# A change to a kernel

A Trainium2 kernel in Tile for eight cores. Each change is traced through the code before it is run; then its result is given, and at the end why.

## The inputs

From the reference program:

~~~python
D_MODEL = 1024
BATCH = 1
SEQ = 1024
DEPTH = 2
RMS_EPS = 1e-5
CONV_WIDTH = 4
MLSTM_HEADS = 4
MLSTM_DH = D_MODEL // (2 * MLSTM_HEADS)
MLSTM_W = MLSTM_HEADS * MLSTM_DH
MLSTM_CHUNK = 64
DIFF_HEADS = 4
DIFF_DH = D_MODEL // (4 * DIFF_HEADS)
DIFF_DV = 2 * DIFF_DH
DIFF_QK_W = DIFF_HEADS * DIFF_DH
DIFF_W = DIFF_HEADS * DIFF_DV
Q_BLOCK = 128
AB_SPLITS = (2 * MLSTM_W, MLSTM_W, MLSTM_W, MLSTM_HEADS, MLSTM_HEADS,
             2 * DIFF_QK_W, 2 * DIFF_QK_W, DIFF_W)
AB_IN = sum(AB_SPLITS)
AB_OUT_IN = MLSTM_W + DIFF_W
SSM_INNER = 2 * D_MODEL
SSM_HEADDIM = 64
SSM_HEADS = SSM_INNER // SSM_HEADDIM
SSM_STATE = 128
SSM_GROUPS = 8
SSM_HPG = SSM_HEADS // SSM_GROUPS
SSM_CONV_CH = SSM_INNER + 2 * SSM_GROUPS * SSM_STATE
SSM_IN = SSM_INNER + SSM_CONV_CH + SSM_HEADS
SSM_CHUNK = 64
D_FF = 4 * D_MODEL
kernel_name = "hybrid_mlstm_diffattn_mamba2"
~~~

The reference program's inputs, by name, type and shape, before any split over the cores:

~~~text
x: bfloat16 [1, 1024, 1024]
norm_mix_g: bfloat16 [2, 1024]
norm_mlp_g: bfloat16 [2, 1024]
ab_w_in: bfloat16 [1, 1024, 3592]
ab_conv_w: bfloat16 [1, 4, 1024]
ab_conv_b: bfloat16 [1, 1024]
ab_i_bias: bfloat16 [1, 4]
ab_f_bias: bfloat16 [1, 4]
ab_mnorm_g: bfloat16 [1, 512]
ab_lam_q1: bfloat16 [1, 64]
ab_lam_k1: bfloat16 [1, 64]
ab_lam_q2: bfloat16 [1, 64]
ab_lam_k2: bfloat16 [1, 64]
ab_dnorm_g: bfloat16 [1, 512]
ab_w_out: bfloat16 [1, 1024, 1024]
ssm_w_in: bfloat16 [1, 1024, 6176]
ssm_conv_w: bfloat16 [1, 4, 4096]
ssm_conv_b: bfloat16 [1, 4096]
ssm_dt_bias: bfloat16 [1, 32]
ssm_a_log: bfloat16 [1, 32]
ssm_d: bfloat16 [1, 32]
ssm_norm_g: bfloat16 [1, 2048]
ssm_w_out: bfloat16 [1, 2048, 1024]
mlp_w1: bfloat16 [2, 1024, 4096]
mlp_w2: bfloat16 [2, 4096, 1024]
final_g: bfloat16 [1024]
~~~

## The kernel

This version passes the check below. Parts that the changes do not touch are left out, as marked.

~~~python
import math
import ml_dtypes
import numpy as np
from concourse import bass, mybir
P = 128
BF = mybir.dt.bfloat16
F32 = mybir.dt.float32
A = mybir.ActivationFunctionType
O = mybir.AluOpType
AX = mybir.AxisListType
D = 1024
HT = 512
EPS = 1e-5
# ... lines 14 to 21 left out
def _tables():
    i = np.arange(P)
    ident = np.eye(P)
# ... lines 25 to 28 left out
    square = np.concatenate([ident, upper, lower_strict, future, ones], axis=1)
    alibi = np.zeros((8, 2, D))
    pos = np.arange(D)
# ... lines 32 to 36 left out
R_MQ, R_MK, R_MBQ, R_MBK, R_MG, R_DG = 0, 4, 8, 9, 10, 11
# ... lines 38 to 40 left out
class Net:
    def __init__(self, tc, ins, outs):
        self.tc, self.nc, self.ins, self.out = tc, tc.nc, ins, outs[0]
    def ps(self, dtype=F32, free=512):
        return self.psum.tile([P, free], dtype, name="ps", tag="ps", bufs=self.banks[0])
    def pj(self, dtype=F32, free=512):
        return self.psum.tile([P, free], dtype, name="pj", tag="pj", bufs=self.banks[1])
    def mm(self, out, lhsT, rhs, start, stop):
        return self.nc.tensor.matmul(out, lhsT, rhs, start=start, stop=stop)
    def pn(self):
        return self.psum.tile([P, 512], F32, name="pn", tag="pn", bufs=self.banks[2])
    def banked(self, name, ps, pj, pn=0):
        self.banks = (ps, pj, pn)
        return self.tc.tile_pool(name=name, bufs=1, space=bass.MemoryType.PSUM, reuse_waits="tile")
    def after(self, inst, prev, sync=False):
# ... lines 56 to 58 left out
        get = lambda i: getattr(i, "ins", i)
        self.tc.add_manual_dep(
            get(inst), get(prev).name, mybir.DependencyInfo(kind, mybir.DependencyReason.DATA),
# ... lines 62 to 66 left out
        nc.scalar.activation(out, out, A.Ln, bias=self.one)
    def load_inputs(self):
        nc, ins, cst = self.nc, self.ins, self.cst
        pid = self.pid
        h4 = pid % 4
        sq_np, al_np = _tables()
        sq = cst.tile([P, 5 * P], BF, name="sq")
# ... lines 74 to 79 left out
        for i in range(4):
            t = self.wk.tile([P, D], BF, name=f"xa{i}", tag=f"pb{i % 2}", bufs=2)
            nc.sync.dma_start(out=t[:], in_=ins["x"][0, P * i:P * i + P, :])
            self.xa.append(t)
        self.xo = self.mx.tile([P, D], BF, name="xo")
        for half in range(2):
            nc.sync.dma_start(
                out=self.xo[64 * half:64 * half + 64, :],
                in_=ins["x"][0, bass.ds(pid * 64 + HT * half, 64), :],
            )
        self.ident, self.upper, self.lstrict, self.future, self.ones = (
            sq[:, P * j:P * (j + 1)] for j in range(5)
        )
        late = cst.tile([P, P], BF, name="late")
        nc.gpsimd.memset(late[:], 0.0)
        hs = bass.ds(h4 * P, P)
        self.small = small = cst.tile([P, 24], BF, name="small")
# ... lines 97 to 100 left out
        base = pid * P + (pid // 4) * 1544
# ... lines 102 to 114 left out
        s.dma_start(out=early[R_MG:R_MG + 1, :], in_=ins["ab_mnorm_g"][0:1, hs])
        s.dma_start(out=early[R_DG:R_DG + 1, :], in_=ins["ab_dnorm_g"][0:1, hs])
        s.dma_start(out=early[R_GM0:R_GM0 + 8, :], in_=ins["norm_mlp_g"][0, :].rearrange("(r c) -> r c", c=P))
        self.early = early
        self.raw = [self.mx.tile([P, 3 + D], BF, name=f"raw{j}") for j in range(2)]
        self.qk = [self.mx.tile([P, D], BF, name=f"qk{j}") for j in range(2)]
        self.QA = [self.qk[0], self.raw[0]]
        self.KA = [self.qk[1], self.raw[1]]
        alibi = nc.inline_tensor(al_np.reshape(16, D), name="tab_alibi")
        for m in range(2):
            s.dma_start(out=self.KA[m][64:66, 0:D], in_=alibi[bass.ds(pid * 2, 2), :])
# ... lines 126 to 132 left out
    def late_loads(self):
        nc, ins, late, pid, s = self.nc, self.ins, self.late, self.pid, self.nc.sync
        self.gate_t = self.cst.tile([1, 8], BF, name="gate")
# ... lines 136 to 148 left out
        offs = [pid * 256, pid * 256 + P, pid * P + 2048, pid * P + 3072]
# ... lines 150 to 152 left out
        for t in range(2):
            row(R_SG + t, ins["ssm_norm_g"][0:1, bass.ds(pid * 256 + P * t, P)])
        bcast(8, ins["ssm_dt_bias"][0:1, bass.ds(pid * 4, 4)], 4)
        bcast(12, ins["ssm_a_log"][0:1, bass.ds(pid * 4, 4)], 4)
        bcast(16, ins["ssm_d"][0:1, bass.ds(pid * 4, 4)], 4)
# ... lines 158 to 166 left out
    def load_w1(self, l):
        self.w1[l] = self.cst.tile([P, 8, 512], BF, name="w1", tag="w1")
# ... lines 169 to 171 left out
    def load_spill(self):
        nc, w2, src = self.nc, self.w2[1], self.ins["mlp_w2"][1]
        wx = self.sp.tile([P, 6, D], BF, name="wx", tag="wss")
        fl = lambda t: t[:].rearrange("p a b -> p (a b)")
        e0, e1 = (t[:].rearrange("p k r t -> p (k r t)") for t in self.evA)
        spots = [e0[:, D * j:D * j + D] for j in range(4)]
        spots += [(fl(self.mrecv[0]), fl(self.mrecv[1])), (fl(self.xres[0]), fl(self.xres[1]))]
        spots += [wx[:, j, :] for j in range(6)] + [e1[:, D * j:D * j + D] for j in range(4)]
# ... lines 180 to 189 left out
    def load_ring(self, src, n, first=0):
        out = []
        for k in range(first, first + n):
            t = self.wpool.tile([P, D], BF, name="wr", tag="wr")
# ... lines 194 to 196 left out
    def prep(self):
        nc, cst, wk = self.nc, self.cst, self.wk
        self.epsc = cst.tile([P, 4], F32, name="epsc")
        nc.vector.memset(self.epsc[:, 0:1], EPS)
# ... lines 201 to 204 left out
        self.neghalf = cst.tile([P, 4], F32, name="neghalf")
        nc.gpsimd.memset(self.neghalf[:], -0.5)
        self.one_row = cst.tile([P, HT], BF, name="one_row")
        nc.gpsimd.memset(self.one_row[:], 1.0)
        pw = self.pj()
        for _ in range(3):
            self.mm(pw[:], self.ident, self.one_row[:], True, True)
        gcol = cst.tile([P, 8], F32, name="gcol")
# ... lines 213 to 215 left out
        xns = self.xa + [wk.tile([P, D], BF, name="xn", tag="dT", bufs=2)]
        st = cst.tile([P, 5, 2], F32, name="st0")
        jk = wk.tile([P, D], BF, name="jkx", tag="dT", bufs=2)
        pts = {}
        def stat(i):
            nc.scalar.activation(jk[:], xs[i][:], A.Square, accum_out=st[:, i, 0:1])
            nc.scalar.activation(st[:, i, 1:2], st[:, i, 0:1], A.Ln, scale=1.0 / D, bias=self.eps)
            nc.scalar.activation(st[:, i, 1:2], st[:, i, 1:2], A.Exp, scale=-0.5)
        def scale(i):
            nc.vector.tensor_scalar(xns[i][:], xs[i][:], st[:, i, 1:2], None, op0=O.mult)
        def turn(i):
            pts[i] = pt = self.ps(BF, D)
            for k in range(8):
                nc.tensor.transpose(pt[:, P * k:P * k + P], xns[i][:, P * k:P * k + P], self.ident)
        def evac(i):
            p3 = pts[i][:].rearrange("p (k t) -> p k t", k=8)
            if i < 4:
# ... lines 233 to 236 left out
                for k in range(n, 8):
                    nc.scalar.activation(h0a[:, k, P * i:P * i + P], p3[:, k, :], A.Copy, scale=gcol[:, k:k + 1])
# ... lines 239 to 242 left out
        scale(0)
        stat(1)
        turn(0)
        pg = self.ps(BF, D)
        nc.tensor.transpose(pg[:, 0:8], self.gx[:], self.ident[0:8, 0:8])
        nc.vector.tensor_copy(gcol[:], pg[:, 0:8])
        scale(1)
# ... lines 250 to 252 left out
        scale(2)
# ... lines 254 to 256 left out
        scale(4)
# ... lines 258 to 260 left out
        scale(3)
# ... lines 262 to 266 left out
        for m in range(2):
            nc.gpsimd.memset(self.QA[m][64:66, 0:D], -0.125)
        self.f_upper = cst.tile([P, P], F32, name="f_upper")
        nc.gpsimd.tensor_copy(self.f_upper[:], self.upper)
        self.f_ones = cst.tile([P, P], F32, name="f_ones")
        nc.gpsimd.tensor_copy(self.f_ones[:], self.ones)
        self.f_ident = cst.tile([P, P], F32, name="f_ident")
        nc.gpsimd.tensor_copy(self.f_ident[:], self.ident)
        self.f_lstrict = cst.tile([P, P], F32, name="f_lstrict")
        nc.gpsimd.tensor_copy(self.f_lstrict[:], self.lstrict)
        self.ecols = cst.tile([P, 20], F32, name="ecols")
        self.xres = [cst.tile([P, 8, 64], BF, name=f"xr0_{h}") for h in range(2)]
        self.late_loads()
    def early_cols(self):
        nc = self.nc
        pr = self.pj(BF, D)
        nc.tensor.transpose(pr[:, 0:20], self.early[:], self.ident[0:20, 0:20])
        nc.vector.tensor_copy(self.ecols[:], pr[:, 0:20])
    def own_rows(self):
        nc = self.nc
        px = self.pj(BF, D)
        for k in range(8):
            nc.tensor.transpose(px[:, P * k:P * k + P], self.xo[:, P * k:P * k + P], self.ident)
        p3 = px[:].rearrange("p (k t) -> p k t", k=8)
        for h in range(2):
            nc.scalar.copy(self.xres[h][:], p3[:, :, 64 * h:64 * h + 64])
    def late_prep(self):
        nc = self.nc
        pr = self.ps(BF, D)
        nc.tensor.transpose(pr[:, 0:P], self.late[:], self.ident)
        self.lcols = self.cst.tile([P, P], F32, name="lcols")
        nc.vector.tensor_copy(self.lcols[:], pr[:, 0:P])
    def col(self, r):
        return self.ecols[:, r:r + 1] if r < L0 else self.lcols[:, r - L0:r - L0 + 1]
    def scale_w1(self, l, ks, eng):
        for k in ks:
            eng.tensor_scalar(
                self.w1[l][:, k, :], self.w1[l][:, k, :],
                self.col((R_GM0, R_GM1)[l] + k), None, op0=O.mult)
# ... lines 306 to 319 left out
    def project(self, ev, wt, c0):
        ps = self.pj()
# ... lines 322 to 324 left out
    def gate_cols(self):
        nc = self.nc
        h4 = self.pid % 4
# ... lines 328 to 336 left out
    def mlstm_setup2(self):
        nc, pool = self.nc, self.mx
        h4 = self.pid % 4
# ... lines 340 to 343 left out
        for j in range(10):
            nc.vector.tensor_scalar(self.mdiag[:, j, :], self.ident, self.col(R_MQ + j), None, op0=O.mult)
    def m_values(self, hf, st, b):
        nc, wk = self.nc, self.wk
# ... lines 348 to 351 left out
        pv = self.pn() if hf == 0 and b == 3 else self.pj()
# ... lines 353 to 357 left out
        nc.scalar.copy(st["og", hf][:, b, :], pv[:, 128:256])
    def s8(self, st, name):
        st[name] = self.wk.tile([P, 8], F32, name=name, tag=f"{name}8")
# ... lines 361 to 375 left out
        nc, wk = self.nc, self.wk
# ... lines 377 to 382 left out
        for hf in range(2):
# ... lines 384 to 392 left out
        init = 0.0 if hf == 0 else self.Mb[0][:, 511:512]
        nc.vector.tensor_tensor_scan(self.Mb[hf][:], pU[:], self.zero.broadcast_to([P, HT]), init,
                                     op0=O.max, op1=O.max)
    def m_diag(self, hf, st):
        nc, wk = self.nc, self.wk
        u = self.u[:, 4 * hf:4 * hf + 4]
        dd = wk.tile([P, 4, P], F32, name="dd", tag="du", bufs=2)
        Mb3 = self.Mb[hf][:].rearrange("p (b t) -> p b t", b=4)
        nc.vector.tensor_tensor(dd[:], Mb3, u.unsqueeze(2).broadcast_to([P, 4, P]), op=O.subtract)
        nc.vector.tensor_scalar(dd[:], dd[:], 0.0, None, op0=O.max)
        st["ed", hf] = ed = wk.tile([P, 4, P], BF, name="ed", tag=f"ed{hf}")
        nc.scalar.activation(ed[:], dd[:], A.Exp, scale=-1.0, bias=self.lnsc)
    def m_mask(self, hf, st):
        ed = st["ed", hf]
        self.nc.gpsimd.tensor_tensor(ed[:], ed[:], self.upper.unsqueeze(1).broadcast_to([P, 4, P]), op=O.mult)
    def m_last(self, hf, st):
        nc = self.nc
        if "md" not in st:
            self.s8(st, "md")
        md = st["md"]
        for b in range(4):
            junk = self.wk.tile([P, P], BF, name="jkf", tag="jkf", bufs=2)
            nc.vector.scalar_tensor_tensor(junk[:], self.Mb[hf][:, P * b:P * b + P], 1.0, self.f_ident[:],
                                           op0=O.mult, op1=O.mult, accum_out=md[:, 4 * hf + b:4 * hf + b + 1])
    def m_gate4(self, hf, st):
        nc = self.nc
        if "ng" not in st:
            self.s8(st, "ng")
        sl = slice(4 * hf, 4 * hf + 4)
        ng = st["ng"][:, sl]
        nc.vector.tensor_tensor(ng, st["F"][:, sl], st["md"][:, sl], op=O.add)
        nc.vector.tensor_scalar(ng, ng, -1.0, 40.0, op0=O.mult, op1=O.min)
        nc.scalar.activation(ng, ng, A.Exp, scale=2.0)
    def m_sig(self, hf, st):
        nc = self.nc
        og = st["og", hf]
        st["go", hf] = go = self.wk.tile([P, 4, P], BF, name="go", tag=f"go{hf}")
        nc.scalar.activation(og[:], og[:], A.Tanh, scale=0.5)
        nc.gpsimd.tensor_scalar(go[:], og[:], 0.5, 0.5, op0=O.mult, op1=O.add)
    def m_proj(self, hf, qi):
        t0 = HT * hf
        ps = self.project(self.h0[hf], self.wab, P * qi)
        self.nc.scalar.copy(self.raw[qi][:, 3 + t0:3 + t0 + HT], ps[:])
    def m_conv(self, hf, qi):
        nc = self.nc
        t0 = HT * hf
        pc = self.pj()
        for j in range(4):
            self.mm(pc[:], self.mdiag[:, 4 * qi + j, :], self.raw[qi][:, t0 + j:t0 + j + HT], j == 0, False)
        self.mm(pc[:], self.mdiag[:, 8 + qi, :], self.one_row[:], False, True)
        th = self.wk.tile([P, HT], F32, name="th", tag="th", bufs=2)
        nc.scalar.activation(th[:], pc[:], A.Tanh, scale=0.5)
        nc.vector.scalar_tensor_tensor(self.qk[qi][:, t0:t0 + HT], th[:], 1.0, pc[:], op0=O.add, op1=O.mult)
    def m_exp(self, hf, st, js):
        nc, wk = self.nc, self.wk
        for j in js:
# ... lines 449 to 455 stand in the diff
        nc, wk = self.nc, self.wk
        t0 = HT * hf
        jb = j - 4 * hf
        c0 = max(jb, 0) * P
        e0 = max(jb + 1, 0) * P
        pS = self.ps()
        self.mm(pS[:, c0:HT], self.qk[1][:, P * j:P * j + P], self.qk[0][:, t0 + c0:t0 + HT], True, True)
        if j % 2 == 0:
            st["ptp"] = wk.tile([P, 2, HT], BF, name="ptp", tag=f"pb{j // 2 % 2}", bufs=2)
        pt = st["ptp"][:, j % 2, :]
        if e0 < HT:
            nc.vector.tensor_tensor(pt[:, e0:HT], pS[:, e0:HT], st["E", hf, j][:, e0:HT], op=O.mult)
        if jb >= 0:
            nc.vector.tensor_tensor(pt[:, c0:e0], pS[:, c0:e0], st["ed", hf][:, jb, :], op=O.mult)
        st.setdefault(("PT", hf), []).append(pt)
    def m_pv(self, hf, st):
        nc, wk = self.nc, self.wk
        nb = 4 * hf
        st["pN", hf] = pN = [self.pn(), self.pn()]
        ss = wk.tile([P, 4], F32, name="ss", tag=f"ss{hf}")
        junk = wk.tile([P, P], BF, name="jk", tag="jk")
        st["m", hf] = m = wk.tile([P, 4], F32, name="m", tag=f"m{hf}")
        for i in range(2):
            for b in (2 * i, 2 * i + 1):
                dst = pN[i][:, 129 * (b % 2):129 * (b % 2) + 129]
                for j in range(nb + b + 1):
                    self.mm(dst, st["PT", hf][j][:, P * b:P * b + P], self.vext[:, j, :], j == 0, j == nb + b)
            den = pN[i][:, 0:258].rearrange("p (b c) -> p b c", c=129)[:, :, 128]
            for c in (2 * i, 2 * i + 1):
                nc.scalar.activation(junk[:], pN[i][:, 129 * (c % 2):129 * (c % 2) + 128], A.Square,
                                     accum_out=ss[:, c:c + 1])
            mi = m[:, 2 * i:2 * i + 2]
            nc.scalar.activation(mi, den, A.Square)
            nc.vector.tensor_tensor(mi, mi, st["ng"][:, nb + 2 * i:nb + 2 * i + 2], op=O.max)
            nc.vector.scalar_tensor_tensor(mi, mi, EPS * P, ss[:, 2 * i:2 * i + 2], op0=O.mult, op1=O.add)
            yield
# ... lines 492 to 499 stand in the diff
            nc.scalar.activation(mi, mi, A.Exp, scale=-0.5)
            for b in g:
                src = st["pN", hf][b // 2][:, 129 * (b % 2):129 * (b % 2) + 128]
# ... lines 503 to 508 stand in the diff
            nc.scalar.activation(self.mo[hf][:, sl], pT[:, sl], A.Copy, scale=self.col(R_MG))
    def mlstm_arm(self):
        st = {}
        st["G"] = self.wk.tile([P, 2, 8], F32, name="G", tag="G8")
        self.mlstm_setup()
# ... lines 514 to 519 stand in the diff
        self.m_gate1(st)
        self.m_proj(0, 0)
        self.nc.scalar.preload_act_table_set(EXP_SET)
        self.m_gate2(st)
        self.own_rows()
        self.m_proj(0, 1)
        self.m_sig(0, st)
        self.m_sig(1, st)
        self.m_gate3(0, st)
        self.m_conv(0, 0)
        self.m_diag(0, st)
        self.m_mask(0, st)
        self.m_exp(0, st, range(4))
        self.m_gate3(1, st)
        self.m_conv(0, 1)
        self.m_exp(1, st, range(2))
        self.m_proj(1, 0)
        for j in range(3):
            self.m_score(0, st, j)
        self.m_exp(1, st, range(2, 4))
        self.m_proj(1, 1)
        self.m_score(0, st, 3)
        self.m_diag(1, st)
        self.m_mask(1, st)
        self.m_last(0, st)
        self.m_conv(1, 0)
        self.m_last(1, st)
        self.m_conv(1, 1)
        self.m_exp(1, st, range(4, 8))
        self.m_gate4(0, st)
        self.m_gate4(1, st)
        self.m_score(1, st, 0)
        self.m_score(1, st, 1)
        for _ in self.m_pv(0, st):
            pass
        self.nc.scalar.preload_act_table_set(LN_SET)
        self.m_score(1, st, 2)
        self.m_score(1, st, 3)
        mo = self.m_out(0, st, (range(4),))
        next(mo)
        self.m_score(1, st, 4)
        self.m_score(1, st, 5)
        for _ in mo:
            pass
        pv, mo = self.m_pv(1, st), self.m_out(1, st)
        next(pv)
        self.m_score(1, st, 6)
        self.m_score(1, st, 7)
        next(mo)
        next(pv)
        next(mo)
        for _ in mo:
            pass
    def diff_lam(self):
        nc, pool = self.nc, self.mx
        pr = pool.tile([P, 2, 64], F32, name="lampr")
# ... lines 576 to 583 left out
    def d_proj(self, hf, qi):
        nc = self.nc
        t0 = HT * hf
        dst = (self.QA, self.KA)[qi]
        ps = self.project(self.h0[hf], self.wab, P * qi)
        k = -0.125 if qi == 0 else 1.0
        nc.scalar.activation(dst[0][0:64, t0:t0 + HT], ps[0:64, :], A.Copy, scale=k)
        nc.vector.tensor_scalar(dst[1][0:64, t0:t0 + HT], ps[64:128, :], k, None, op0=O.mult)
    def d_values(self, hf):
        ev = self.h0[hf]
        nb = 4 * hf
        for i in range(2):
            pv = self.pj()
# ... lines 597 to 601 left out
            self.nc.scalar.copy(self.vext[:, nb + 2 * i:nb + 2 * i + 2, 0:128],
                                pv[:, 0:256].rearrange("p (b e) -> p b e", b=2))
            yield
    def d_mm(self, st, g, m):
        nc, wk = self.nc, self.wk
        ps = self.psum.tile([P, D], F32, name="sc", tag="sc", bufs=2)
        nm = wk.tile([P, 2], F32, name="nm", tag="nm", bufs=4)
        o = 0
        for i, blk in enumerate(g):
            nk = (blk + 1) * P
            for c in range(0, nk, HT):
                n = min(HT, nk - c)
                last = c + n == nk
                self.mm(ps[:, o + c:o + c + n], self.QA[m][0:66, P * blk:P * blk + P],
                        self.KA[m][0:66, c:c + n], True, not last)
                if last:
                    self.mm(ps[:, o + nk - P:o + nk], self.ident, self.future, False, True)
            nc.vector.tensor_reduce(nm[:, i:i + 1], ps[:, o:o + nk], axis=AX.X, op=O.min)
            o += nk
        st["sc", g, m] = ps, nm
    def d_exp(self, st, g, m):
        nc, wk = self.nc, self.wk
        ps, nm = st["sc", g, m]
        pb = wk.tile([P, D], BF, name=f"pb{m}", tag=f"pb{m}", bufs=2)
        l1 = wk.tile([P, 2], F32, name="l", tag="l", bufs=4) if m else None
        o = 0
        for i, blk in enumerate(g):
            nk = (blk + 1) * P
            l = l1[:, i:i + 1] if m else st["l0"][:, blk:blk + 1]
            nc.scalar.activation(pb[:, o:o + nk], ps[:, o:o + nk], A.Exp, scale=-1.0, bias=nm[:, i:i + 1],
                                 accum_out=l)
            o += nk
        st["P", g, m] = pb
        st["l1", g] = l1
    def d_coef(self, st, g):
        nc, wk = self.nc, self.wk
        n = len(g)
        b0 = min(g)
        rl = wk.tile([P, 2], F32, name="rl", tag="rl", bufs=2)
        nc.vector.reciprocal(rl[:, 0:n], st["l1", g][:, 0:n])
        cc = wk.tile([P, 2], F32, name="cc", tag="cc", bufs=2)
        nc.vector.tensor_scalar(cc[:, 0:n], st["l0"][:, b0:b0 + n], self.nlam[:], None, op0=O.mult)
        for i, blk in enumerate(g):
            st["dg", blk] = dg = wk.tile([P, P], BF, name="dg", tag="dg", bufs=2)
            nc.vector.tensor_scalar(dg[:], self.ident, cc[:, blk - b0:blk - b0 + 1], rl[:, i:i + 1],
                                    op0=O.mult, op1=O.mult)
    def d_turn_mm(self, st, g):
        P0, P1 = st["P", g, 0], st["P", g, 1]
        tiles = []
        o = 0
        for blk in g:
            tiles += [(blk, o + P * j) for j in range(blk + 1)]
            o += (blk + 1) * P
        pds = []
        for c in range(0, len(tiles), 4):
            pd = self.pj()
            for i, (blk, a) in enumerate(tiles[c:c + 4]):
                sl = slice(a, a + P)
                self.mm(pd[:, P * i:P * i + P], P0[:, sl], self.ident, True, False)
                self.mm(pd[:, P * i:P * i + P], P1[:, sl], st["dg", blk][:], False, True)
            pds.append((pd, P * c, P * len(tiles[c:c + 4])))
        st["pd", g] = pds
    def d_turn_copy(self, st, g):
        nc, wk = self.nc, self.wk
        dT = wk.tile([P, D], BF, name="dT", tag="dT", bufs=2)
        for gi, (pd, c, n) in enumerate(st["pd", g]):
            if gi == 0:
                nc.scalar.copy(dT[:, c:c + n], pd[:, 0:n])
# ... lines 670 to 676 stand in the diff
        for i, blk in enumerate(g):
            for j in range(blk + 1):
                self.mm(pN[:, P * i:P * i + P], st["dT", g][:, o:o + P], self.vext[:, j, 0:128], j == 0, j == blk)
                o += P
# ... lines 681 to 694 stand in the diff
        nc.vector.tensor_tensor(q, q, st["ss"][:, a:b], op=O.add)
        nc.scalar.activation(q, q, A.Ln, scale=1.0 / P)
        nc.scalar.activation(q, q, A.Exp, scale=-0.5)
    def d_hm(self, st, hm, blks):
        for blk in blks:
            self.nc.vector.tensor_scalar(hm[:, blk % 4, :], st["hr", blk], st["q"][:, blk:blk + 1], 1.0 - LAM_INIT,
                                         op0=O.mult, op1=O.mult)
    def d_send(self, hf, hm):
        nc = self.nc
        pT = self.pj(BF, D)
        for b in range(4):
            nc.tensor.transpose(pT[:, P * b:P * b + P], hm[:, b, :], self.ident)
        nc.scalar.activation(self.mo[hf], pT[:, 0:HT], A.Copy, scale=self.col(R_DG))
    def diff_arm(self):
        wk = self.wk
        st = {}
        st["l0"] = wk.tile([P, 8], F32, name="l0a", tag="l0a")
        st["ss"] = wk.tile([P, 8], F32, name="dss", tag="dss")
# ... lines 713 to 722 stand in the diff
        self.d_proj(0, 1)
        self.own_rows()
# ... lines 725 to 730 stand in the diff
            if i in fill:
                fill[i]()
            if i > 1 and i + 1 < n:
# ... lines 734 to 739 stand in the diff
            if i + 1 < n:
# ... lines 741 to 762 stand in the diff
        tc = self.tc
        nc = self.nc
        mx = self.mx
        self.vext = mx.tile([P, 8, 129], BF, name="vext")
        self.pre = mx.tile([P, 9], F32, name="pre")
# ... lines 768 to 780 stand in the diff
        return self.out_proj(hf, self.w_out0, lambda k: mr[:, k, :], 8, self.xres[hf], 0)
    def out_proj(self, hf, w, rhs_k, nk, xin, l):
        return self.out_proj_evac(self.out_proj_mm(w, rhs_k, nk), hf, xin, l)
    def out_proj_mm(self, w, rhs_k, nk, ds=range(8), ps=None):
        ps = ps or self.ps()
        for d in ds:
            for k in range(nk):
                self.mm(ps[:, 64 * d:64 * d + 64], w[k][:, P * d:P * d + P], rhs_k(k), k == 0, k == nk - 1)
        return ps
    def out_proj_send(self, ps, hf, xin, l):
        nc, act = self.nc, self.act
        p3 = ps[:].rearrange("p (d t) -> p d t", d=8)
        xb = act.tile([P, 8, 64], BF, name=f"xb{l}_{hf}", tag=f"xb{hf}")
        nc.vector.tensor_tensor(xb[:], p3, xin[:], op=O.add)
        self.send_ag(xb, self.ev1[l][hf])
    def out_proj_keep(self, ps, hf, xin, l):
        x1 = self.act.tile([P, 8, 64], F32, name=f"x1{l}_{hf}", tag=f"x1{hf}")
        self.nc.vector.tensor_tensor(x1[:], ps[:].rearrange("p (d t) -> p d t", d=8), xin[:], op=O.add)
        return x1
    def out_proj_evac(self, ps, hf, xin, l):
        self.out_proj_send(ps, hf, xin, l)
        return self.out_proj_keep(ps, hf, xin, l)
    def square(self, x):
        sq = self.act.tile([P, 8, 64], BF, name="sqx", tag="sqx", bufs=2)
        self.nc.scalar.activation(sq[:], x[:], A.Square)
        return sq
    def sumsq(self, sq):
        ps = self.ps()
        for d in range(8):
            self.mm(ps[:, 0:64], self.ones, sq[:, d, :], d == 0, d == 7)
        return ps
    def mlp_s1(self, l, hf):
        nc, act = self.nc, self.act
        ev = self.ev1[l][hf]
        hid = act.tile([P, 8, 4, 64], BF, name="hid", tag=f"hid{hf}")
        for f in range(4):
            ps = self.pj()
            for k in range(8):
                self.mm(ps[:], self.w1[l][:, k, P * f:P * f + P], self.rhs(ev, k), k == 0, k == 7)
            r = act.tile([P, HT], BF, name="rl", tag="rl", bufs=2)
            nc.scalar.activation(r[:], ps[:], A.Relu)
            r3 = r[:].rearrange("p (s t) -> p s t", s=8)
            nc.vector.tensor_tensor(hid[:, :, f, :], r3, r3, op=O.mult)
            if f < 3:
                yield
        self.send_a2a(hid[:].rearrange("p s f t -> p s (f t)"), self.hrecv[l][hf][:])
    def mlp_rr(self, sq):
        nc = self.nc
        pss = self.sumsq(sq)
        rr = self.act.tile([P, 64], F32, name="rr", tag="rr", bufs=2)
        nc.vector.tensor_scalar(rr[:], pss[:, 0:64], 1.0 / D, EPS, op0=O.mult, op1=O.add)
        nc.vector.reciprocal(rr[:], rr[:])
        return rr
    def mlp_s2(self, l, hf, x1, rr, out):
        nc, act = self.nc, self.act
        ps = self.ps()
        hr = self.hrecv[l][hf]
        for s in range(8):
            for f in range(4):
                for d in range(8):
                    k = 4 * s + f
                    self.mm(ps[:, 64 * d:64 * d + 64], self.w2[l][k][:, P * d:P * d + P],
                            hr[:, s, 64 * f:64 * f + 64], k == 0 and d == 0, k == 31 and d == 7)
# ... lines 844 to 850 left out
    def rstd(self, sq):
# ... lines 852 to 854 left out
        nc.scalar.activation(rs[:], pss[:, 0:64], A.Ln, scale=1.0 / D, bias=self.eps)
        nc.scalar.activation(rs[:], rs[:], A.Exp, scale=-0.5)
# ... lines 857 to 863 left out
    def ssm_load(self):
        nc, ins, cst, pid = self.nc, self.ins, self.cst, self.pid
        w = self.sp.tile([P, 8, 772], BF, name="wss", tag="wss")
        src = ins["ssm_w_in"][0].rearrange("(k p) c -> p k c", p=P)
        self.chain(nc.sync.dma_start(out=w[:, :, 0:256], in_=src[:, :, bass.ds(pid * 256, 256)]))
        self.chain(nc.sync.dma_start(out=w[:, :, 256:260], in_=src[:, :, bass.ds(pid * 4 + 6144, 4)]))
        self.chain(nc.sync.dma_start(out=w[:, :, 260:516], in_=src[:, :, bass.ds(pid * 256 + 2048, 256)]))
        self.chain(nc.sync.dma_start(out=w[:, :, 516:644], in_=src[:, :, bass.ds(pid * 128 + 4096, 128)]))
        self.chain(nc.sync.dma_start(out=w[:, :, 644:772], in_=src[:, :, bass.ds(pid * 128 + 5120, 128)]))
        self.wss = w
    def ssm_scale(self):
        for k in range(8):
            self.nc.vector.tensor_scalar(self.wss[:, k, :], self.wss[:, k, :], self.col(R_GX1 + k), None, op0=O.mult)
    def ssm_setup(self):
        nc, sp = self.nc, self.sp
        self.sdiag = sp.tile([P, 20, P], BF, name="sdiag")
        for j in range(20):
            nc.vector.tensor_scalar(self.sdiag[:, j, :], self.ident, self.col(R_ST + j), None, op0=O.mult)
# ... lines 882 to 890 left out
        for i in range(2):
            nc.vector.tensor_scalar(self.ddiag[:, i, :], self.ident, dc[:, i:i + 1], 0.5, op0=O.mult, op1=O.mult)
# ... lines 893 to 895 left out
        self.S = [sp.tile([P, 4, 64], F32, name=f"S{i}") for i in range(2)]
# ... lines 897 to 904 left out
        for hf, st in enumerate(sts):
# ... lines 906 to 911 left out
    def ssm_z(self, hf, st):
        nc = self.nc
        ev = self.ev2[hf]
        for c in range(4):
            pz = self.pj()
# ... lines 917 to 919 left out
            nc.scalar.copy(st["zr"][:, c, :], pz[:, 0:256])
# ... lines 921 to 930 left out
        nc.scalar.activation(na, na, A.Ln, bias=self.one)
# ... lines 932 to 944 left out
    def keep_warm(self, n):
        pw = self.pj()
        for _ in range(n):
            self.mm(pw[:], self.ident, self.one_row[:], True, True)
    def s_proj(self, hf, j):
        ps = self.project(self.ev2[hf], self.wss, 260 + P * j)
        if hf == 1:
            self.nc.vector.tensor_copy(self.sraw[j][:, 0:3], self.sraw[j][:, HT:HT + 3])
        self.nc.scalar.copy(self.sraw[j][:, 3:3 + HT], ps[:])
    def silu(self, dst, src):
# ... lines 955 to 959 left out
        self.nc.scalar.activation(th[:], src, A.Tanh, scale=0.5)
        self.nc.vector.scalar_tensor_tensor(dst, th[:], 1.0, src, op0=O.add, op1=O.mult)
    def s_conv(self, j, st):
        pc = self.pj()
# ... lines 964 to 983 left out
    def ssm_chunks(self, hf, st):
# ... lines 985 to 988 left out
        px = self.ps(BF, D)
        for c in range(4):
            for i in range(2):
                nc.tensor.transpose(px[:, 256 * c + P * i:256 * c + P * i + P], xc[i][:, cs[c]], self.ident)
# ... lines 993 to 1002 left out
        pxb = self.ps(BF, D)
        for c in range(4):
            nc.tensor.transpose(pxb[:, cs[c]], xc[2][:, cs[c]], self.ident)
        BT = sk.tile([P, HT], BF, name="BT", tag="BT")
        nc.scalar.activation(BT[:], pxb[:, 0:HT], A.Copy, scale=0.25)
# ... lines 1008 to 1026 left out
        for c in range(4):
            Sb.append(self.Sb)
            if not (hf == 1 and c == 3):
# ... lines 1030 to 1036 left out
                nc.scalar.copy(self.Sb[:], new[:])
# ... lines 1038 to 1042 left out
        py = []
# ... lines 1044 to 1079 left out
        def root(q):
            p = slice(2 * q, 2 * q + 2)
            nc.vector.tensor_scalar(q2[:, p], ss[:, p], 1.0 / 256, 4.0 * EPS, op0=O.mult, op1=O.add)
            nc.gpsimd.tensor_tensor(q2[:, p], q2[:, p], self.neghalf[:, p], op=O.pow)
        def scale(q):
            for c in (2 * q, 2 * q + 1):
                nc.vector.tensor_scalar(yz[:, c, :], yz[:, c, :], q2[:, c:c + 1], None, op0=O.mult)
        def turn(q):
            if q == 0:
                st["pT"] = self.ps(BF, D)
            pT = st["pT"]
            for c in (2 * q, 2 * q + 1):
                for i in range(2):
                    nc.tensor.transpose(pT[:, HT * i + P * c:HT * i + P * c + P], yz[:, c, P * i:P * i + P],
                                        self.ident)
            for i in range(2):
                o = HT * i + 256 * q
                src = pT[:, o:o + 256].rearrange("p (s t) -> p s t", s=4)
                nc.scalar.activation(so[:, 4 * q:4 * q + 4, i, :], src, A.Copy, scale=self.col(R_SG + i))
        for fn, q in ((evac, 0), (squares, 0), (evac, 1), (root, 0), (squares, 1), (root, 1), (scale, 0),
                      (scale, 1), (turn, 0), (turn, 1)):
# ... lines 1101 to 1103 left out
    def final(self, hf, x1, rr):
        nc, act = self.nc, self.act
        hr = self.hrecv[1][hf]
# ... lines 1107 to 1111 left out
        def turn(a, b, sm):
            if not acc:
                acc["s"], acc["t"] = self.ps(), self.ps(BF, D)
            pss, pt = acc["s"], acc["t"]
            self.mm(pss[:, 0:1], sm.rearrange("p a t -> p (a t)"), self.ones[:, 0:1], a == 0, b == 8)
            for d in range(a, b):
                pp = 64 * (d // 4)
                nc.tensor.transpose(pt[pp:pp + 64, P * (d % 4):P * (d % 4) + P], xg[:, d, :], self.ident)
        prev = None
        for a, b in ((0, 8),) if hf == 0 else ((0, 4), (4, 6), (6, 7), (7, 8)):
            n = b - a
            ps = self.ps() if hf == 0 else self.pj()
            loop = ((d, k) for k in range(32) for d in range(8)) if hf == 0 else \
                ((d, k) for d in range(a, b) for k in range(32))
            for d, k in loop:
                o = 64 * (d - a)
                first, end = (k == 0 and d == 0, k == 31 and d == 7) if hf == 0 else (k == 0, k == 31)
                self.mm(ps[:, o:o + 64], self.wcol(self.w2[1][k], d),
                        hr[:, k // 4, 64 * (k % 4):64 * (k % 4) + 64], first, end)
                if hf == 0 and d == 7 and k % 4 == 3 and k < 31:
                    yield
            if prev is not None:
                turn(*prev)
            prev = None
            p3 = ps[:, 0:64 * n].rearrange("p (d t) -> p d t", d=n)
            nc.vector.tensor_tensor(x[:, a:b, :], p3, rr[:].unsqueeze(1).broadcast_to([P, n, 64]), op=O.mult)
            nc.vector.tensor_tensor(x[:, a:b, :], x[:, a:b, :], x1[:, a:b, :], op=O.add)
            nc.scalar.activation(sq[:, a:b], x[:, a:b, :].unsqueeze(2).broadcast_to([P, n, 2, 64]), A.Square)
            nc.vector.tensor_tensor(xg[:, a:b, :], x[:, a:b, :], gf[:, a:b].unsqueeze(2).broadcast_to([P, n, 64]),
                                    op=O.mult)
            sm = sq[:, a]
            if n > 1:
                sm = self.sk.tile([P, 2, 64], BF, name="sm4", tag="cbm" if a else "BT")
                with nc.allow_low_precision("each partial sum is rounded like its terms"):
                    nc.vector.tensor_reduce(sm[:], sq[:, a:b].rearrange("p d c t -> p c t d"), axis=AX.X, op=O.add)
                sm = sm[:]
            prev = a, b, sm
            yield
        turn(*prev)
        pss, pt = acc["s"], acc["t"]
        q = act.tile([P, 1], F32, name="qf", tag=f"qf{hf}")
        nc.scalar.activation(q[:], pss[:, 0:1], A.Ln, scale=1.0 / D, bias=self.eps)
        nc.scalar.activation(q[:], q[:], A.Exp, scale=-0.5)
        fs = act.tile([P, 2, 256], BF, name="fs", tag="rl", bufs=2)
        nc.vector.tensor_scalar(fs[:, 0, :], pt[:, 0:256], q[:], None, op0=O.mult)
        nc.vector.tensor_scalar(fs[:, 1, :], pt[:, 256:512], q[:], None, op0=O.mult)
        out = self.out[0, HT * hf:HT * hf + HT, :].rearrange("(r t) d -> t r d", t=64)
        buf = self.evB[hf][:].rearrange("p k r t -> p (k r t)").rearrange("p (h r f) -> p h r f", h=2, r=8)
        for h in range(2):
            s = self.next_sem()
            dst = buf[:, h]
            inc = self.cc.remote_dma_broadcast_einops(dst, fs[:, h, :], remote_sem=s, repeat="R p f -> S p R f")
            self.cc.wait_inc(s, inc, acquire=[dst])
        for h in range(2):
            eng = nc.scalar if hf == 1 and h == 1 else nc.sync
            for j in range(2):
                c = HT * j + 256 * h
                eng.dma_start(out=out[:, :, c:c + 256], in_=buf[64 * j:64 * j + 64, h])
        yield
    def run(self):
        tc, nc = self.tc, self.nc
        self.sem_i = 0
        with (
            tc.tile_pool(name="cst", bufs=1) as self.cst,
            tc.tile_pool(name="wpool", bufs=32) as self.wpool,
        ):
            cst = self.cst
            self.pid = nc.partition_id()
            self.evA = [cst.tile([P, 8, 8, 64], BF, name=f"evA{j}") for j in range(2)]
            self.evB = [cst.tile([P, 8, 8, 64], BF, name=f"evB{j}") for j in range(2)]
            self.ev0, self.ev2 = self.evA, self.evA
            self.ev1 = [self.evB, self.evB]
            self.mrecv = [cst.tile([P, 8, 64], BF, name=f"mrecv{j}") for j in range(2)]
            self.mo2 = cst.tile([P, 2, HT], BF, name="mo2")
# ... lines 1186 to 1191 stand in the diff
                with tc.tile_pool(name="act", bufs=1) as self.act:
                    with tc.tile_pool(name="mx", bufs=1) as self.mx, tc.tile_pool(name="wk", bufs=1) as self.wk:
                        with tc.manual_schedule(engines=ENGINES):
                            with self.banked("pp", 5, 3) as self.psum:
                                self.load_inputs()
                                self.prep()
                            self.mixer0()
                    with (
                        tc.tile_pool(name="sp", bufs=1, reuse_waits="tile") as self.sp,
                        tc.tile_pool(name="sk", bufs=1, reuse_waits="tile") as self.sk,
                        self.banked("pb", 4, 4) as self.psum,
                    ):
                        with tc.manual_schedule(engines=ENGINES):
                            self.back()
# ... lines 1206 to 1211 stand in the diff
        self.gate(self.evB[1])
        self.w2[0] += self.load_ring(self.ins["mlp_w2"][0], 8, 24)
        self.ssm_load()
        rr = []
        for hf in range(2):
            for i, _ in enumerate(self.mlp_s1(0, hf)):
                if i == 1:
                    rr.append(self.mlp_rr(sq1[hf]))
                if hf == 1 and i == 1:
                    self.late_prep()
        self.load_w1(1)
        x2 = []
        self.ssm_setup()
        for _ in self.mlp_s2(0, 0, x1[0], rr[0], x2):
            pass
        nc.scalar.preload_act_table_set(LN_SET)
        sq2 = [self.square(x2[0])]
        for i, _ in enumerate(self.mlp_s2(0, 1, x1[1], rr[1], x2)):
            if i == 1:
                self.send_norm(x2[0], sq2[0], 0)
                self.ssm_scale()
        self.gate(self.evA[0])
        w_so = self.load_ring(self.ins["ssm_w_out"][0], 16)
        self.w2[1] = self.load_ring(self.ins["mlp_w2"][1], 16)
        sq2.append(self.square(x2[1]))
        self.zr2 = self.act.tile([P, 2, 4, 256], BF, name="zr2", tag="hid0")
        self.zs2 = self.act.tile([P, 2, 4, 256], BF, name="zs2", tag="hid1")
        self.flip = 0
        sts = [{}, {}]
        self.ssm_begin(sts)
        sA, sB = sts
        def seg(hf, c):
            self.ssm_seg(c, sts[hf])
            if c < 2:
                self.ssm_mask(c + 2, sts[hf])
        for i, _ in enumerate(self.ssm_z(0, sA)):
            if i == 2:
                self.send_norm(x2[1], sq2[1], 1)
        ca = self.ssm_chunks(0, sA)
        cb = self.ssm_chunks(1, sB)
        A_, B_ = (lambda: next(ca, None)), (lambda: next(cb, None))
        zb = self.ssm_z(1, sB)
        self.s_proj(0, 2)
        self.s_proj(0, 3)
        self.ssm_dt(0)
        self.ssm_mask(0, sA)
        self.ssm_mask(1, sA)
        self.s_proj(0, 0)
        self.s_zsilu(0, sA)
        self.s_proj(0, 1)
        self.ssm_ex(0)
        self.scale_w1(1, range(8), nc.vector)
        self.s_zsilu(1, sA)
        self.s_conv(0, sA)
        seg(0, 0)
        self.s_conv(1, sA)
# ... lines 1268 to 1273 left out
        next(zb)
        A_()
        next(zb)
        A_()
        next(zb)
        next(zb)
# ... lines 1280 to 1312 left out
        def op1_mm(hf, ds=range(8), ps=None):
# ... lines 1314 to 1332 left out
        next(s1)
# ... lines 1334 to 1338 left out
        next(s1)
# ... lines 1340 to 1345 left out
        for _ in range(4):
            next(fin[0])
# ... lines 1348 to 1351 left out
        for _ in range(4):
            next(fin[0])
        fin.append(self.final(1, x3[1], rr[1]))
        next(fin[1])
# ... lines 1356 to 1361 left out
~~~

## The check

Each version is built for the chip and then run in the instruction-level simulator with its race detector on. The run must end, and the outputs must be finite and agree with the reference within bounds. A version can fail by a data race, a semaphore race, a deadlock, NaN or inf, wrong values, a read of memory that it has not written, or a refusal by the build. The simulator fills memory that was never written with NaN and refuses most reads of bytes that still belong to an earlier tile. Tile gives a tile its slot at its first write; tiles of one tag take their slots in the order in which the code first writes them, while other ready work may be reordered; a deadlock over slots is found when the kernel is built.

## Change 1, to the kernel above

~~~diff
--- before.py
+++ after.py
@@ -449,7 +449,7 @@
             e0 = max(j - 4 * hf + 1, 0) * P
             if e0 == HT:
                 continue
-            E = self.evB[1 - hf][:, j].rearrange("p r t -> p (r t)")
+            E = self.evB[hf][:, j].rearrange("p r t -> p (r t)")
             nc.scalar.activation(E[:, e0:HT], self.Mb[hf][:, e0:HT], A.Exp, scale=-1.0, bias=self.ub[:, j:j + 1])
             st["E", hf, j] = E
     def m_score(self, hf, st, j):
@@ -492,8 +492,11 @@
     def m_out(self, hf, st, groups=((0, 1), (2, 3))):
         nc = self.nc
         m = st["m", hf]
-        hm = self.wk.tile([P, 4, P], BF, name="hm", tag="hm")
-        pT = self.ps(BF, D)
+        if hf:
+            hm = self.hlast
+        else:
+            hm = self.wk.tile([P, 4, P], BF, name="hm", tag="hm")
+            pT = self.ps(BF, D)
         for g in groups:
             mi = m[:, g[0]:g[-1] + 1]
             nc.scalar.activation(mi, mi, A.Ln, scale=1.0 / P)
@@ -503,6 +506,8 @@
                 nc.vector.scalar_tensor_tensor(hm[:, b, :], src, m[:, b:b + 1], st["go", hf][:, b, :],
                                                op0=O.mult, op1=O.mult)
             yield
+            if hf:
+                continue
             for b in g:
                 nc.tensor.transpose(pT[:, P * b:P * b + P], hm[:, b, :], self.ident)
             sl = slice(P * g[0], P * g[-1] + P)
@@ -514,6 +519,7 @@
         for b in range(4):
             self.m_values(0, st, b)
         self.early_cols()
+        self.nc.vector.tensor_copy(self.gsel[:], self.col(R_MG))
         self.mlstm_setup2()
         for b in range(4):
             self.m_values(1, st, b)
@@ -670,7 +676,7 @@
             else:
                 nc.vector.tensor_copy(dT[:, c:c + n], pd[:, 0:n])
         st["dT", g] = dT
-    def d_pv(self, st, g):
+    def d_pv(self, st, g, last=False):
         nc = self.nc
         pN = self.pj()
         o = 0
@@ -681,14 +687,16 @@
         for i, blk in enumerate(g):
             junk = self.wk.tile([P, P], BF, name="jk", tag="jk")
             nc.scalar.activation(junk[:], pN[:, P * i:P * i + P], A.Square, accum_out=st["ss"][:, blk:blk + 1])
-            if len(g) == 1:
+            if not last:
                 st["hr", blk] = hr = st["hrt", blk // 4][:, blk % 4, :]
-                nc.scalar.copy(hr, pN[:, 0:P])
+                nc.scalar.copy(hr, pN[:, P * i:P * i + P])
             else:
                 st["hr", blk] = pN[:, P * i:P * i + P]
-    def d_norm_pre(self, st):
-        st["q"] = self.wk.tile([P, 8], F32, name="dq", tag="dq")
-        self.nc.vector.scalar_tensor_tensor(st["q"][:], st["l0"][:], EPS * P, st["l0"][:], op0=O.mult, op1=O.mult)
+    def d_norm_pre(self, st, a, b):
+        if "q" not in st:
+            st["q"] = self.wk.tile([P, 8], F32, name="dq", tag="dq")
+        l0 = st["l0"][:, a:b]
+        self.nc.vector.scalar_tensor_tensor(st["q"][:, a:b], l0, EPS * P, l0, op0=O.mult, op1=O.mult)
     def d_norm(self, st, a, b):
         nc = self.nc
         q = st["q"][:, a:b]
@@ -713,10 +721,10 @@
         for h in range(2):
             st["hrt", h] = wk.tile([P, 4, P], F32, name="hr", tag="du", bufs=2)
         va, vb = self.d_values(0), self.d_values(1)
-        gs = [(3,), (2,), (7,), (6,), (5,), (4,), (1, 0)]
+        gs = [(3,), (2,), (1, 0), (7,), (6,), (5,), (4,)]
         n = len(gs)
-        fill = {0: lambda: self.d_proj(1, 0), 1: lambda: self.d_proj(1, 1)}
-        spare = {0: va, 1: va, 2: vb, 3: vb}
+        fill = {1: lambda: self.d_proj(1, 0), 2: lambda: self.d_proj(1, 1)}
+        spare = {0: (va, va), 3: (vb,), 4: (vb,)}
         def first(i):
             self.d_mm(st, gs[i], 0)
         self.d_proj(0, 0)
@@ -725,6 +733,7 @@
         first(0)
         self.d_exp(st, gs[0], 0)
         self.early_cols()
+        self.nc.vector.tensor_copy(self.gsel[:], self.col(R_DG))
         self.diff_lam()
         for i in range(n):
             self.d_mm(st, gs[i], 1)
@@ -734,6 +743,8 @@
                 self.d_pv(st, gs[i - 2])
             if i > 0:
                 self.d_turn_mm(st, gs[i - 1])
+            if i + 1 == n:
+                self.d_send(0, hm)
             self.d_exp(st, gs[i], 1)
             if i > 0:
                 self.d_turn_copy(st, gs[i - 1])
@@ -741,22 +752,22 @@
                 first(i + 1)
                 self.d_exp(st, gs[i + 1], 0)
             self.d_coef(st, gs[i])
-            if i in spare:
-                next(spare[i], None)
+            for v in spare.get(i, ()):
+                next(v, None)
+            if i == n - 2:
+                self.d_norm_pre(st, 0, 4)
+                self.d_norm(st, 0, 4)
+                hm = wk.tile([P, 4, P], BF, name="hm", tag="hm")
+                self.d_hm(st, hm, range(4))
         self.d_pv(st, gs[n - 3])
         self.d_turn_mm(st, gs[n - 1])
-        self.d_norm_pre(st)
+        self.d_norm_pre(st, 4, 8)
         self.d_turn_copy(st, gs[n - 1])
         self.d_pv(st, gs[n - 2])
-        self.d_pv(st, gs[n - 1])
-        self.d_norm(st, 2, 8)
-        hm = wk.tile([P, 4, P], BF, name="hm", tag="hm")
-        self.d_hm(st, hm, range(4, 8))
-        self.d_norm(st, 0, 2)
-        self.d_send(1, hm)
-        hm = wk.tile([P, 4, P], BF, name="hm", tag="hm")
-        self.d_hm(st, hm, (2, 3, 0, 1))
-        self.d_send(0, hm)
+        self.d_pv(st, gs[n - 1], True)
+        self.d_norm(st, 5, 8)
+        self.d_norm(st, 4, 5)
+        self.d_hm(st, self.hlast, (5, 6, 7, 4))
     def send_mo(self, hf):
         self.send_a2a(self.mo[hf].rearrange("p (s f) -> p s f", s=8), self.mrecv[hf][:])
     def mixer0(self):
@@ -768,13 +779,20 @@
         self.u = mx.tile([P, 8], F32, name="u")
         self.ub = mx.tile([P, 8], F32, name="ub")
         self.Mb = [mx.tile([P, HT], F32, name=f"Mb{j}") for j in range(2)]
-        with tc.If(self.pid < 4) as c:
+        with tc.If(self.pid > 3) as c:
+            with self.banked("pd", 0, 4, 0) as self.psum:
+                self.diff_arm()
+        with c.Else():
             with self.banked("pm", 3, 3, 2) as self.psum:
                 self.mlstm_arm()
-        with c.Else():
-            with self.banked("pd", 0, 4, 0) as self.psum:
-                self.diff_arm()
         self.send_mo(0)
+    def mixer_end(self):
+        nc = self.nc
+        pT = self.pj(BF, D)
+        for b in range(4):
+            nc.tensor.transpose(pT[:, P * b:P * b + P], self.hlast[:, b, :], self.ident)
+        nc.vector.tensor_scalar(self.mo[1][:, 0:256], pT[:, 0:256], self.gsel[:], None, op0=O.mult)
+        nc.scalar.activation(self.mo[1][:, 256:512], pT[:, 256:512], A.Copy, scale=self.gsel[:])
         self.send_mo(1)
     def out_proj0(self, hf):
         mr = self.mrecv[hf]
@@ -1186,6 +1204,8 @@
             self.mo = [self.mo2[:, j, :] for j in range(2)]
             hrecv = [cst.tile([P, 8, 256], BF, name=f"hrecv{j}") for j in range(2)]
             self.hrecv = [hrecv, hrecv]
+            self.hlast = hrecv[0][:, 0:2, :].rearrange("p a (b t) -> p (a b) t", b=2)
+            self.gsel = cst.tile([P, 1], F32, name="gsel")
             self.srecv = [cst.tile([P, 8, 128], BF, name=f"srecv{j}") for j in range(2)]
             shared = self.evA + self.evB + self.mrecv + hrecv + self.srecv
             with tc.collective(replica_groups=GROUPS, shared_outs=[t[:] for t in shared], sems=20) as self.cc:
@@ -1206,6 +1226,7 @@
     def back(self):
         nc = self.nc
         self.scale_w1(0, range(8), nc.vector)
+        self.mixer_end()
         x1 = [self.out_proj0(0), self.out_proj0(1)]
         self.keep_warm(9)
         sq1 = [self.square(x) for x in x1]
~~~

### Trace

1. Hunks in order.
 - `m_exp`: E moves from `evB[1 - hf]` to `evB[hf]`.
 - `m_out`: for hf=1, `hm` is `self.hlast`, with no `pT`, transposes or `mo[1]` write.
 - `mlstm_arm`: copies `col(R_MG)` to `gsel`.
 - `d_pv`: takes `last`; all blocks but the last group are copied to `hrt`.
 - `d_norm_pre`: works on a slice.
 - `diff_arm`: new `gs`, `fill` and `spare`, a `gsel` copy, half 0 sent at i=6, half 1 written to `hlast`.
 - `mixer0`: arms swapped under `If(self.pid > 3)`; `send_mo(1)` moves to `mixer_end`, which transposes `hlast` into a `pj` bank and evacuates it on two engines.
 - `run`: `hlast` is a view of `hrecv[0]`, and `gsel` is [P,1] F32.
 - `back`: calls `mixer_end` after `scale_w1`.

2. E placement. hf=0 skips j=3 (`e0 == HT`), so it writes `evB[0][:, 0..2]`; hf=1 writes `evB[1][:, 0..6]`. Does either destroy live data on this core? The halves stay disjoint. `h0[0]` has its last printed reads in `m_values(0,..)` and `m_proj(0,1)`, both before `m_exp(0, ...)`. Could `h0[1]`, read later in `m_proj(1,0)`, lie in evB? The old code wrote both evB buffers before that read, so a passing version excludes it.

3. Can a peer write evB remotely while E is read? `ev1` is evB, and a peer's `send_ag` into `evB[0]` needs its `out_proj0(0)`, hence `mrecv[0]` from every core, hence this core's `send_mo(0)`. That follows the whole arm. `evB[1]` needs `mrecv[1]`, so `send_mo(1)`, later still. The E reads precede both sends through the data.

4. `hlast` shape. `hrecv[0][:, 0:2, :]` is [P,2,256]. Splitting 256 into b=2, t=128 gives [P,4,128] with strides 256 and 128, which merge to a uniform 128. All later indices `[:, b, :]` are in range and the dtype is BF.

5. Is every `hlast` block written before `mixer_end` reads it? In mlstm, `m_out(1)` has groups (0,1),(2,3). The first `next(mo)` writes b=0,1; the next `next(pv)` fills `pN[1]` and m[2:4]; the second `next(mo)` passes `continue`, then writes b=2,3; the final loop ends the generator. In diff, `d_hm(st, self.hlast, (5, 6, 7, 4))` gives blk % 4 = 1,2,3,0. Four blocks on either path, and `pT` is never touched when hf is 1.

6. `hrecv[0]` is also a remote destination: `send_a2a(hid, self.hrecv[l][hf][:])`. Can a peer overwrite it before the transposes here read it? A peer's `mlp_s1(0,0)` reads `evB[0]`, to which this core contributes through `out_proj0(0)`. In `back` that call follows `mixer_end()`. TensorE matmuls start and complete in program order (the Trainium skill, TensorE page), and the DVE add that makes `xb` waits for the later matmuls. So the chain is transposes, out_proj matmuls, xb, send, peer's hid, write to `hrecv[0]`. This supposes that the manual schedule keeps the code's PE order; the list `ENGINES` and the body of `send_ag` are left out.

7. `gsel`. It is written in both arms after `early_cols()`, which fills `ecols`; R_MG=10 and R_DG=11 are rows loaded into `early`. It lies in `cst`, so it outlives `wk`. A first write inside an arm, with a read after it, is what `ecols` has too: it is tiled in `prep` and written only by `early_cols`. As an F32 [P,1] pointer it is legal for `tensor_scalar` and for `scale=`.

8. `mixer_end` PSUM. One `pj(BF, D)` is 2 KiB, one bank; the four transposes use columns 0..511. DVE reads 0:256 and ACT reads 256:512 of the same bank and partitions, which by the PSUM page of the Trainium skill collide if simultaneous. Does anything order them? Tile serializes same-bank accesses of two engines within one tensor, so they run one after the other. Outputs go to SBUF and cover all 512 columns of `mo[1]`. `send_mo(1)` follows.

9. Diff loop by hand, n=7, groups 3,2,(1,0),7,6,5,4.
 - i=0: `d_mm((3,),1)` uses tokens 0..511 from `d_proj(0,*)`. The spare runs `va` twice, giving vext 0..3. `first(1)` uses block 2.
 - i=1: `d_proj(1,0)`; turn of block 3.
 - i=2: `d_proj(1,1)`, then `d_pv((3,))` with vext 0..3 ready, then `first(3)`, block 7, whose nk=1024 needs both projections of half 1; both precede it.
 - i=3, 4: `vb` gives vext 4,5, then 6,7. `d_pv` takes (2,) and (1,0).
 - i=5: `d_pv((7,))` needs vext 0..7, complete since i=4.
 - i=6: no `d_pv` in the loop; afterwards come gs[4]=(6,), gs[5]=(5,), gs[6]=(4,). Every group is consumed once.

10. Group (1,0) in the middle. `d_mm` puts block 1 in columns 0:256 and block 0 in 256:384 of the same bank. Block 0's start clears bits after block 1's future-mask matmul has finished its group, so no sum is lost. `d_coef` allocates two `dg` tiles with bufs=2 at i=2; those of blocks 3 and 2 had their last reads in `d_turn_mm` at i=1 and at i=2, both earlier in the code. At i=3 `d_turn_mm(gs[2])` precedes the next `d_coef`. `b0 = 0` and the column `blk - b0` stay right. The `hr` copy now uses `P * i`, so block 1 takes columns 0:128 and block 0 takes 128:256.

11. Norms. At i=5 `d_norm_pre(0, 4)` reads l0[0:4], written by `d_exp(...,0)` by i=2, and `d_norm(0,4)` reads ss[0:4], complete at i=4. After the loop `d_norm_pre(4, 8)` has l0[4:8]; block 4's came at i=5 through `d_exp(gs[6], 0)`. `d_norm(5,8)` and `d_norm(4,5)` follow the three `d_pv` calls. `d_hm` reads hr 0..3 and 5..7 from `hrt`, and hr 4 from PSUM, one PSUM tensor input, which is allowed.

12. Does `d_send(0, hm)` at i=6 form a cycle over slots? `pj` has 4 banks. `d_turn_mm((5,))` makes 6 tiles, so 2 banks; `pT` is a third; earlier ones have readers already issued. The transposes wait for `d_hm` on DVE, which waits for ACT's Ln and Exp, all placed in i=5 and depending on nothing from i=6. `sc` takes 2×2 banks, with 4 for `pj`: eight in total. `hm` is allocated once, so its single buffer does not turn over.

13. The swap. The conditions partition cores 0..3 and 4..7 exactly as before, and `Else` directly follows its `If`. Of the two arms, the diff arm is now the first to write the shared tags (`du`, `pb0`, `pb1`, `hm`, `jk`); each arm's tiles have their last readers inside that arm. The sends keep the order mo 0, mo 1. Added space is `gsel`, a few bytes per partition.

14. Weighing. No printed line yields a missing write, a wrong index or a slot cycle. The riskiest new access is `hlast` inside remotely written `hrecv[0]`; it is closed by `self.mixer_end()` standing before `x1 = [self.out_proj0(0), ...]`, on which every peer's hid depends. What remains is the unseen ordering inside the sends and the gate. The forecast is that the version passes.

Verdict before the run: it passes the check (chance of passing: 84 in 100).

### Result

The version passed the check.

## Why change 1 passed

A near version failed with a data race:

~~~text
concourse.bass_interp.WorkerRaceCondition: Worker process crashed during simulation: 1 (exit code 1), 2 (exit code 1), 3 (exit code 1), 4 (exit code 1)
Worker 1 raised bass_rust.RaceCondition: Multi-core race on evB0_109: prior op issued by core 0, current op issued by core 4 (detected on core 0)
WRITE(evB0_109) without proper synchronization with prior op READ(evB0_109) which is core 0 DVE instruction #109, but this WRITE is only synchronized with core 0 DVE instructions through #108.
[cut]
~~~

From that version to this one:

~~~diff
--- before.py
+++ after.py
@@ -450,5 +450,5 @@
             if e0 == HT:
                 continue
-            E = self.evB[1 - hf][:, j].rearrange("p r t -> p (r t)")
+            E = self.evB[hf][:, j].rearrange("p r t -> p (r t)")
             nc.scalar.activation(E[:, e0:HT], self.Mb[hf][:, e0:HT], A.Exp, scale=-1.0, bias=self.ub[:, j:j + 1])
             st["E", hf, j] = E
~~~

The weakest place is `E = self.evB[hf][:, j]...`, because `ev1` is `evB`: each half's E block lies where peers later push their `xb`. A peer's push into `evB[0]` comes from `out_proj0(0)`, which needs `mrecv[0]`, hence core 0's `send_mo(0)`. That send needs `mo[0]`, which depends on every half-0 score through `m_pv(0, st)`, but no half-1 score feeds it. With `evB[hf]`, all E in `evB[0]` is half 0 and has been consumed. E in `evB[1]` is half 1, and `send_mo(1)` needs `hlast`, which depends on all half-1 scores.

The near version used `evB[1 - hf]`, so half-1 E lay in `evB[0]`. Its message gives a write to `evB0_109` from core 4, ordered on core 0 only through DVE #108, against the read #109. That read is a half-1 `m_score` multiply by E, likely j = 4: in the code it directly follows the four `hm` products of `m_out(0)`, the last DVE work on which `mo[0]` depends.

The index also stood in the passing kernel. There `m_out(1)` wrote `mo[1]` inside the arm, before `send_mo(0)`; likely the send after the join waited for it as well. The printed lines do not prove that. The rule comes from the code and the message: a remote write is ordered after what the enabling send depends on and the compute ahead of that on the same engine ("through #108"), not after all that stands earlier in the code.

On a chip. No chip run of this version is shown, and a pass in the simulator leaves that open.

The trace in hindsight. The forecast was right. Step 3 decided it with its last sentence, "The E reads precede both sends through the data", which holds only half by half: half 0's reads precede `send_mo(0)` and half 1's precede `send_mo(1)`, and that is enough for `evB[hf]`. Step 3 is false in "That follows the whole arm": `send_mo(0)` stands after the arm in the code but depends only on `mo[0]`, and the near version was ordered only through DVE #108. By that reasoning `evB[1 - hf]` would also have been safe, so the half-by-half pairing that matters went unstated, and step 14 ranked `hlast` as riskiest instead. Step 6 rested on the unseen `ENGINES` order and `send_ag` body; the pass does not print either, but it shows that the simulator found no race on the `hlast` reuse and that the build found no slot cycle at step 12.

To carry over. When a change moves the write that one half's send reads past a join, check for each scratch buffer that peers later overwrite that its last local read feeds the very send that permits the overwrite, or stands on its engine ahead of a compute instruction that does, half by half, not merely that it stands earlier in the code.
